# A change to a kernel

A Trainium2 kernel in raw Bass. Each change is traced through the code before it is run; then its result is given, and at the end why.

## The inputs

From the reference program:

~~~python
D_MODEL = 2048
BATCH = 1
SEQ = 256
DEPTH = 2
GRID_W = 64
N_MIXERS = 2
HEAD_DIM = 128
A_HEADS = 16
A_KV_HEADS = 4
ROPE_THETA = 10000.0
A_Q_BLOCK = 128
A_QKV_WIDTH = (A_HEADS + 2 * A_KV_HEADS) * HEAD_DIM
B_GROUPS = ((128, 1), (512, 4), (2048, 16))
B_HEADS_PER_GROUP = 8
B_Q_BLOCK = 64
B_WIDTH = len(B_GROUPS) * B_HEADS_PER_GROUP * HEAD_DIM
B_QKV_WIDTH = 3 * B_WIDTH
REL_BUCKETS = 32
REL_MAX_DISTANCE = 1024
D_FF = 5632
CONV_WIDTH = 3
EPS = 1e-6
NEG_INF = -1e30
N_A_LAYERS = (DEPTH + 1) // 2
N_B_LAYERS = DEPTH // 2
N_MIXERS_2 = 4
GROUP_WIDTH = D_MODEL // N_MIXERS_2
MIX_WIDTH = N_MIXERS_2 * GROUP_WIDTH
N_HEADS = GROUP_WIDTH // HEAD_DIM
Q_BLOCK = 128
RMS_EPS = 1e-6
NEG_INF_2 = -1e30
CMP_LEN = 32
CMP_STRIDE = 16
CMP_HIDDEN = HEAD_DIM
SEL_LEN = 64
SEL_TOPN = 16
WINDOW = 512
FORCED_BONUS = 1e6
MLA_Q_RANK = 384
MLA_KV_RANK = 128
MLA_NOPE = 128
MLA_ROPE = 64
MLA_V = 128
IN_WIDTH = sum(width for _, width in IN_SPLITS)
_drawn_inputs = setup_inputs
def setup_inputs(seed=0):
    out = dict(first_inputs(seed))
    for name, value in second_inputs(seed + 1).items():
        if name != "x":
            out[name + "_2"] = value
    return out
def setup_inputs(seed=0):
    import zlib
    import numpy as np
    out = dict(_drawn_inputs(seed))
    spreads = {}
    factors = {'a_q_gain': 8.0,
     'a_k_gain': 8.0,
     'mix_norm': 6.259,
     'conv_b': 3.063,
     'post_norm_g_2': 2.674,
     'nsa_cmp_pos_k_2': 55.004,
     'nsa_cmp_pos_v_2': 7.559,
     'mla_q_norm_g_2': 8.0,
     'mla_kv_norm_g_2': 8.0}
    for name, (base, spread) in spreads.items():
        noise = np.random.default_rng([zlib.crc32(name.encode()), seed]).standard_normal(out[name].shape)
        drawn = base * np.exp(spread * noise) if base else spread * noise
        out[name] = jnp.asarray(drawn.astype(out[name].dtype))
    for name, factor in factors.items():
        out[name] = (out[name] * factor).astype(out[name].dtype)
    return out
~~~

## The kernel

This version passes the check below. Parts that the changes do not touch are left out, as marked.

~~~python
from contextlib import ExitStack
import concourse.bass as bass
import numpy as np
from concourse import mybir
F32 = mybir.dt.float32
F32R = mybir.dt.float32r
ALU = mybir.AluOpType
ACT = mybir.ActivationFunctionType
AX_X = mybir.AxisListType.X
P = 128
TB = 2
S = TB * P
# ... lines 13 to 109 left out
def make_core(nc, w, ctx):
# ... lines 111 to 118 left out
    c.psum = ctx.enter_context(nc.psum_tensor("bank", [P, 8, 512], F32))
    c.bank = [c.psum[:, i, :] for i in range(8)]
# ... lines 121 to 128 left out
    c.spare = nc.alloc_sbuf_tensor_at("spare", [P, 2 * KT * S], F32, offset=nc.sbuf_base - 8 * KT * S)
# ... lines 130 to 187 left out
def three(pe, out, lh, ll, rh, rl, start, stop, skip=False):
    pe.matmul(out, lh, rh, start=start, stop=False, skip_group_check=skip)
    pe.matmul(out, lh, rl, start=False, stop=False, skip_group_check=skip)
    return pe.matmul(out, ll, rh, start=False, stop=stop, skip_group_check=skip)
def wide_high(c, pe, u, banks, k0):
    pe.wait_ge(c.w_high, u + 1)
    wh = split_view(c, u)[0]
    for i in range(2):
        for k in range(8):
            pe.matmul(banks[:, i, :], wh[:, k, i * P:(i + 1) * P], c.h[:, k0 + k, :, :].rearrange("p a n -> p (a n)"),
                      start=k0 + k == 0, stop=False, skip_group_check=True)
def wide_low(c, pe, u, banks, k0):
    pe.wait_ge(c.w_low, u + 1)
    wl = split_view(c, u)[1]
    for i in range(2):
        for k in range(8):
            ins = pe.matmul(banks[:, i, 0:S], wl[:, k, i * P:(i + 1) * P], c.hh[:, k0 + k, :],
                            start=False, stop=k0 + k == KT - 1, skip_group_check=True)
# ... lines 206 to 213 left out
def stage(c, keep=False):
    st = ExitStack()
    c.stages += 1
    tag = f"st{c.stages}_"
    def sb(name, shape, dt=F32):
        return st.enter_context(c.nc.sbuf_tensor(tag + name, shape, dt))
    before, c.sems = c.sems, ExitStack()
# ... lines 221 to 240 left out
class Boundary:
# ... lines 242 to 312 left out
    def idle_products(self, pe, n):
        c = self.c
        pe.wait_ge(c.o_squared, 8 * self.leaves() + 4)
        for _ in range(n):
            pe.matmul(self.bank(1, 0), c.hh[:, 0, 0:P], c.h[:, 1, :, :].rearrange("p a n -> p (a n)"), start=True, stop=True,
                      skip_group_check=True)
# ... lines 319 to 414 left out
        after, ahead = self.sums(dve, 0), self.sums(dve, 1)
# ... lines 416 to 445 left out
    def enter_pe(self, pe, s):
        if self.kind == "post":
            if s == 0:
                self.idle_products(pe, 13)
# ... lines 450 to 527 left out
class Tables:
    STEPS = 6
    def __init__(self, c, consts, scratch, sem):
        self.c, self.consts, self.scratch = c, consts, scratch
        self.small_rows = c.spare[0:68, 0:2 * P].rearrange("k (i p) -> k i p", i=2)
        self.conv_rows = c.spare[0:2 * FFC, 256:256 + 8 * P].rearrange("k (i a p) -> k i a p", i=2, a=4)
        self.table = c.spare[0:33, 1280:1280 + B_GROUPS * B_HEADS]
        self.hot = c.spare[0:33, 1536:1536 + B_GROUPS * 2 * S].rearrange("r (g n) -> r g n", g=B_GROUPS)
        self.bias_rows = c.spare[0:2 * CHUNKS, 4608:4608 + P]
        self.rows = c.spare[0:B_HEADS, 3072:3072 + B_GROUPS * 2 * S].rearrange("h (g n) -> h g n", g=B_GROUPS)
# ... lines 538 to 568 left out
        c, bank = self.c, self.c.bank[7]
# ... lines 570 to 589 left out
        c, bank = self.c, self.c.bank[7]
# ... lines 591 to 622 left out
        self.before, self.scalar, self.vector, self.jobs = None, {}, {}, {}
def qkv_product(c, consts, n_groups, per_group, take, loads, make_side):
# ... lines 625 to 628 left out
    with st:
# ... lines 630 to 632 left out
        first_in, first_high, first_low, eps_set = (sem(x) for x in ("first_in", "first_high", "first_low", "eps_set"))
# ... lines 634 to 636 left out
        side = make_side(sb, sem, taken, bound)
        own, turned, cleared = (sem(x) for x in ("own", "turned", "cleared"))
        jobs = [(g, job) for g in range(n_groups) for job in side.jobs.get(g, ())]
        first_late = n_groups - (1 if side.lag < per_group else 2)
        assert all(len(side.jobs.get(g, ())) <= 4 for g in range(first_late))
        left = {}
        block = st.enter_context(c.nc.Block())
        def group_before(j):
            g, rest = divmod(j - side.lag, per_group)
            return g - 1 if rest == 0 else -1
        def take_group(dve, g):
            dve.wait_ge(c.w_used, u0 + (g + 1) * per_group)
            bound.await_root(dve)
            for t in range(TB):
                take(dve, g, c.bank[4 + 2 * (g % 2) + t], t, bound).then_inc(taken, 1)
        @block.sync
        def _(sp):
            x = c.w["x"][0].rearrange("(t p) d -> p t d", p=P)
            def load_group(g):
                sp.dma_start(c.x[:, :, g * 512:(g + 1) * 512], x[:, :, g * 512:(g + 1) * 512]).then_inc(c.x_loaded[g], 16)
            sp.dma_start(c.ident[:, :], consts["ident"]).then_inc(g_loaded, 16)
            sp.dma_start(gain_rows[:, :], c.w["mix_norm"].rearrange("l (k p) -> (l k) p", p=P)).then_inc(g_loaded, 16)
            load_group(0)
            for i in range(2):
                sp.dma_start(first_raw[:, 2 * i:2 * i + 2, :], c.units[0][:, 2 * i:2 * i + 2, :]).then_inc(
                    c.arrived[0] if i else first_in, 16)
            for g in range(1, 4):
                load_group(g)
                load_unit(c, sp, g)
            load_unit(c, sp, 4)
            preload(c, sp, loads)
            for j in range(n):
                load_unit(c, sp, u0 + j + RAW)
        @block.scalar
        def _(act):
            def side_work(g):
                if g in side.scalar:
                    side.scalar[g](act)
            def take_jobs(group):
                for i, (g, job) in enumerate(jobs):
                    if g == group:
                        act.wait_ge(turned, i + 1)
                        take_job(act, job, c.bank[i % 4]).then_inc(cleared, 1)
            for name, at in (("ffn_norm", GAIN_FFN), ("pre_norm_g_2", GAIN_PRE)):
                act.dma_start(late_rows[at - GAIN_FFN:at - GAIN_FFN + 2 * KT, :],
                              c.w[name].rearrange("l (k p) -> (l k) p", p=P)).then_inc(late_loaded, 16)
            act.dma_start(late_rows[GAIN_END - GAIN_FFN:GAIN_END - GAIN_FFN + KT, :],
                          c.w["final_norm"].rearrange("(k p) -> k p", p=P)).then_inc(late_loaded, 16)
            act.wait_ge(eps_set, 1)
            act.activation(c.stat[:, 5, 0:1], c.eps[:, 0:1], ACT.Copy)
            act.wait_ge(g_taken, 1)
            for i in range(2):
                bound.high(act, 0, i)
                act.wait_ge(c.arrived[0] if i else first_in, 16)
                act.activation(c.high[0][:, halves[i]], c.raw[0][:, halves[i]], ACT.Copy).then_inc(c.w_high if i else first_high, 1)
            bound.high(act, 1)
            split_high(c, act, u0 + 1)
            bound.high(act, 2)
            for j in range(n):
                if j < n - 1:
                    split_high(c, act, u0 + j + AHEAD)
                if j == 0:
                    bound.high(act, 3)
                if j in (1, 2):
                    bound.square(act, 2 * j - 2)
                    bound.square(act, 2 * j - 1)
                if j == 3:
                    bound.root(act)
                if j % per_group == 0:
                    side_work(j // per_group - 1)
                take_jobs(group_before(j))
            side_work(n_groups - 1)
            for g in range(first_late, n_groups):
                take_jobs(g)
        @block.vector
        def _(dve):
            chain = Chain(dve, own)
            def side_work(g, i):
                if g in side.vector and 0 <= i < len(side.vector[g]):
                    if i == 0:
# ... lines 717 to 722 stand in the diff
            dve.wait_ge(g_taken, 1)
            for i in range(2):
                bound.low(dve, 0, i)
                dve.wait_ge(c.w_high if i else first_high, 1)
                dve.tensor_tensor(c.low[0][:, halves[i]], c.raw[0][:, halves[i]], c.high[0][:, halves[i]].bitcast(F32),
                                  ALU.subtract).then_inc(c.w_low if i else first_low, 1)
            bound.low(dve, 1)
            split_low(c, dve, u0 + 1)
            bound.low(dve, 2)
            for j in range(n):
                if j == 1:
                    bound.low(dve, 3)
                if j == 3:
                    dve.wait_ge(late_turned, 1)
                    dve.tensor_copy(c.gain[:, GAIN_FFN:], c.bank[2][:, 0:5 * KT]).then_inc(late_taken, 1)
                    dve.wait_ge(late_taken, 1)
                    first = c.gain[:, GAIN_PRE:GAIN_PRE + KT]
                    dve.tensor_tensor(first, first, c.gain[:, GAIN_END:GAIN_END + KT], ALU.mult)
                if j < n - 1:
                    split_low(c, dve, u0 + j + AHEAD)
                if j == 2:
                    bound.stats(dve)
                    side.before(chain)
                side_work(j // per_group - 1, j % per_group - side.wait)
                if j % per_group == per_group - 1:
                    take_group(dve, j // per_group)
            for i in range(len(side.vector.get(n_groups - 1, ()))):
                side_work(n_groups - 1, i)
            left[n_groups - 1] = chain.n
        @block.tensor
        def _(pe):
            def transposes(group):
                for i, (g, job) in enumerate(jobs):
                    if g == group:
                        pe.wait_ge(taken, 2 * (g + 1))
                        if left[g]:
                            pe.wait_ge(own, left[g])
# ... lines 760 to 768 stand in the diff
                for k in range(2):
                    kt = 4 * (u - u0) + k0 + k
                    for t in range(TB):
                        ins = three(pe, c.bank[4 + t][:, :], c.hh[:, kt, t * P:(t + 1) * P], c.hl[:, kt, t * P:(t + 1) * P],
                                    wh[:, k0 + k, :], wl[:, k0 + k, :], kt == 0, False)
                return ins
            pe.wait_ge(first_low, 1)
            first_products(u0, 0)
            pe.wait_ge(g_taken, 1)
            bound.turn(pe, 2)
            pe.wait_ge(c.w_low, 1)
            first_products(u0, 2).then_inc(c.w_used, 1)
            pe.wait_ge(c.w_low, 2)
            bound.await_chunks(pe, 4)
            first_products(u0 + 1, 0)
            bound.turn(pe, 3)
            first_products(u0 + 1, 2).then_inc(c.w_used, 1)
            for g in range(n_groups):
                if g >= 2:
                    pe.wait_ge(taken, 2 * (g - 1))
                if g == 1:
                    pe.wait_ge(late_taken, 1)
                for q in range(0 if g else 2, per_group):
                    u = u0 + g * per_group + q
                    if g == 0 and q == 3:
                        pe.wait_ge(late_loaded, 48)
                        pe.transpose(c.bank[2][:, 0:5 * KT], late_rows[:, :], c.ident[0:5 * KT, 0:5 * KT]).then_inc(late_turned, 1)
                    transposes(group_before(g * per_group + q))
                    pe.wait_ge(c.w_low, u + 1)
                    if g == 0:
                        bound.await_chunks(pe, 4 * q)
                    wh, wl = split_view(c, u)
                    for t in range(TB):
                        out = c.bank[4 + 2 * (g % 2) + t][:, :]
                        for k in range(4):
                            kt = 4 * q + k
                            ins = three(pe, out, c.hh[:, kt, t * P:(t + 1) * P], c.hl[:, kt, t * P:(t + 1) * P],
                                        wh[:, k, :], wl[:, k, :], kt == 0, kt == KT - 1)
                    ins.then_inc(c.w_used, 1)
            for g in range(first_late, n_groups):
                transposes(g)
    c.u0 += n
def out_product(c, per_group, bound=None):
    st, sb, sem = stage(c)
    u0 = c.u0
    n = 4 * per_group
    if bound:
        bound.unit = [u0 + (g + 1) * per_group - 1 for g in range(4)]
    with st:
        block = st.enter_context(c.nc.Block())
        def group_before(j, lag):
            g, rest = divmod(j - lag, per_group)
            return g - 1 if rest == 0 and g >= 1 else None
        @block.sync
        def _(sp):
            load_steps(c, sp, n)
        @block.scalar
        def _(act):
            split_high(c, act, u0 + 1)
            for j in range(n):
                if bound and group_before(j, 1) is not None:
                    bound.high(act, group_before(j, 1))
                if bound and group_before(j, 2) is not None:
                    bound.square(act, group_before(j, 2))
                if j < n - 1:
                    split_high(c, act, u0 + j + AHEAD)
        @block.vector
        def _(dve):
            def take(g):
                dve.wait_ge(c.w_used, u0 + (g + 1) * per_group)
                for t in range(TB):
                    cols = c.x[:, t, g * 512:(g + 1) * 512]
                    dve.tensor_tensor(cols, c.bank[SUM_BANK[g] + t], cols, ALU.add)
            split_low(c, dve, u0 + 1)
            for j in range(n):
                g = group_before(j, 0)
                if g is not None:
                    if bound:
                        bound.take(dve, g)
                    else:
# ... lines 849 to 856 left out
        def _(pe):
# ... lines 858 to 873 left out
def ffn(c, layer, enter, leave, scratch=None):
    st, sb, sem = stage(c)
    with st:
# ... lines 877 to 897 left out
        u0, _, slabs, _ = parts[-1]
# ... lines 899 to 901 left out
        def _(sp):
            for u0, s0, slabs, _ in parts:
# ... lines 904 to 906 left out
        def _(act):
# ... lines 908 to 960 left out
        def _(dve):
# ... lines 962 to 1029 left out
        def _(pe):
# ... lines 1031 to 1067 left out
def turn_stage(c, jobs):
    st, sb, sem = stage(c)
    with st:
# ... lines 1071 to 1073 left out
        def _(pe):
# ... lines 1075 to 1079 left out
        def _(act):
# ... lines 1081 to 1085 left out
def attention(c, units, joint=False, make_tables=None):
# ... lines 1087 to 1091 left out
    with st:
# ... lines 1093 to 1104 left out
        if tables:
            @block.sync
            def _(sp):
# ... lines 1108 to 1116 left out
        def _(pe):
# ... lines 1118 to 1165 left out
        def _(dve):
# ... lines 1167 to 1240 left out
        def _(act):
# ... lines 1242 to 1364 left out
class MixerB:
# ... lines 1366 to 1374 left out
    def run(self, enter, leave):
# ... lines 1376 to 1378 left out
        st, _, sem = stage(c)
        with st:
# ... lines 1381 to 1388 left out
            def _(sp):
                self.sync(sp)
            @block.scalar
            def _(act):
                self.scalar(act)
            @block.vector
            def _(dve):
                self.vector(dve)
            @block.tensor
            def _(pe):
# ... lines 1399 to 1615 left out
        bank, slot = 4 + 2 * (m % 2), self.slot(m)
# ... lines 1617 to 1684 left out
        before = self.out_step(s - 1)
# ... lines 1686 to 1711 left out
class Hybrid:
# ... lines 1713 to 1825 left out
    def run(self, ends, out):
# ... lines 1827 to 1830 left out
        st, _, sem = stage(c, keep=True)
# ... lines 1832 to 1837 left out
        with st:
# ... lines 1839 to 1846 left out
            def _(sp):
# ... lines 1848 to 1856 left out
            def _(act):
# ... lines 1858 to 1862 left out
            def _(dve):
# ... lines 1864 to 1870 left out
            def _(pe):
# ... lines 1872 to 1992 left out
    def pe_heads(self, pe, s):
# ... lines 1994 to 2010 left out
        for it in self.heads:
            b = it.n % 2
            if it.value_at == s:
# ... lines 2014 to 2019 left out
                if it.kind == "cmp":
                    ins = pe.matmul(half, it.value(0), self.prob_t[0:N_CMP, b, 0:S], start=it.first, stop=it.last,
                                    skip_group_check=True)
                else:
                    pe.matmul(half, it.value(0), self.prob_t[:, b, 0:S], start=it.first, stop=False,
                              skip_group_check=True)
                    ins = pe.matmul(half[:, P:S], it.value(1), self.prob_t[:, b, 2 * P:3 * P], start=False,
                                    stop=it.last, skip_group_check=True)
# ... lines 2028 to 2056 left out
    def pe_jobs(self, pe, s):
        c, bank = self.c, self.c.bank[3]
# ... lines 2059 to 2125 left out
        if s == F0 + 10:
            begin(17)
            pe.wait_ge(self.rotated, 5)
            pe.matmul(bank[0:H2, 0:S], self.f[:, 2, 1, :], self.strict[:, P:3 * P], start=True, stop=False,
                      skip_group_check=True)
            pe.matmul(bank[0:H2, 0:P], self.f[:, 2, 0, :], self.strict[:, 0:P], start=False, stop=True,
                      skip_group_check=True).then_inc(self.jobs, 1)
# ... lines 2133 to 2154 left out
        bank = 4 + 2 * (n % 2)
# ... lines 2156 to 2172 left out
        c, bank = self.c, self.c.bank[3]
# ... lines 2174 to 2303 left out
        bank = 4 + 2 * (n % 2)
# ... lines 2305 to 2400 left out
        c, bank = self.c, self.c.bank[3]
# ... lines 2402 to 2471 left out
def scoped(c, outer, tag):
    def sb(name, shape, dt=F32):
        return outer.enter_context(c.nc.sbuf_tensor(f"{tag}_{name}", shape, dt))
# ... lines 2475 to 2570 left out
~~~

## The check

Each version is built for the chip and then run in the instruction-level simulator with its race detector on. The run must end, and the outputs must be finite and agree with the reference within bounds. A version can fail by a data race, a semaphore race, a deadlock, NaN or inf, wrong values, a read of memory that it has not written, or a refusal by the build. The simulator fills memory that was never written with NaN and refuses most reads of bytes that still belong to an earlier tile.

## Change 1, to the kernel above

~~~diff
--- before.py
+++ after.py
@@ -717,6 +717,7 @@
                         dve.wait_ge(taken, 2 * (g + 1))
                     side.vector[g][i](chain)
                 left[g] = chain.n
+            dve.memset(c.spare[:, 0:512], 0.0)
             dve.memset(c.eps[:, :], EPS).then_inc(eps_set, 1)
             dve.wait_ge(g_turned, 1)
             dve.tensor_copy(c.gain[:, 0:2 * KT], c.bank[6][:, 0:2 * KT]).then_inc(g_taken, 1)
@@ -760,9 +761,17 @@
                         if i >= 4:
                             pe.wait_ge(cleared, i - 3)
                         transpose_job(c, pe, job, c.bank[i % 4]).then_inc(turned, 1)
+            def idle_products(n):
+                for _ in range(n):
+                    pe.matmul(c.bank[7][:, :], c.h[:, 0, 0, 0:P], c.h[:, 0, :, :].rearrange("p a n -> p (a n)"), start=True, stop=True,
+                              skip_group_check=True)
+            pe.wait_ge(eps_set, 1)
+            idle_products(4)
             pe.wait_ge(g_loaded, 32)
             pe.transpose(c.bank[6][:, 0:2 * KT], gain_rows[:, :], c.ident[0:2 * KT, 0:2 * KT]).then_inc(g_turned, 1)
+            idle_products(6)
             bound.turn(pe, 0)
+            idle_products(9)
             bound.turn(pe, 1)
             def first_products(u, k0):
                 wh, wl = split_view(c, u)
~~~

### Trace

1. Hunks, in order.
- Hunk 1 (vector queue) adds `dve.memset(c.spare[:, 0:512], 0.0)`: 2048 bytes per partition, just before the `c.eps` memset that increments `eps_set`.
- Hunk 2 (tensor queue) adds a local `idle_products(n)`. Its stationary operand is `c.h[:, 0, 0, 0:P]`, its moving operand is `c.h[:, 0, :, :]` (512 columns), and its output is `c.bank[7]`. It adds `pe.wait_ge(eps_set, 1)`, then 4 products before `g_loaded`, 6 after the gain transpose, and 9 between `bound.turn(pe, 0)` and `bound.turn(pe, 1)`.

2. Is the memset on the bytes that the products read? `c.spare` starts at `nc.sbuf_base - 8 * KT * S`. With KT = 2048/128 = 16 and S = 256 that is 32768 bytes, and `2 * KT * S` fp32 elements fill 32768 bytes. `c.h` is indexed [P, KT, 2, S], also 16 * 2 * 256 * 4 = 32768 bytes. If `c.h` is the last tensor allocated before `spare`, columns 0:512 are exactly `c.h[:, 0, :, :]`. Its allocation is in left-out lines, so the alias fits but is not proved; the added code makes sense only with it.

3. Does `eps_set` cover the memset? The increment sits on the following DVE instruction. The Trainium skill's VectorE page says that the next op does not start until the pipe empties, yet it warns that this is no data-visibility fence for a same-engine read. The reader here is PE, behind the completion of the second memset on a strict FIFO engine. The first memset is 512 columns and precedes it, so this handoff is reasonable. ACT's existing `act.wait_ge(eps_set, 1)` still wants 1, and there is one increment: no semaphore trouble.

4. Deadlock? The two memsets wait for nothing printed, so PE leaves `eps_set` at once. The `g_turned` chain that follows is unchanged. No cycle arises.

5. Operand shapes: stationary [128,128], moving [128,512], output [128,512] fp32, 2048 bytes, one bank. This is the form of the `Boundary.idle_products` matmul with another row of `c.h`. The memset writes through an F32 name; whether the builder objects to that alias is not shown.

6. Does bank 7 clash? The gain transpose uses bank 6, first products use banks 4 and 5, and jobs use `c.bank[i % 4]`. Group 1 reaches bank 7 later, through t = 1: 4 + 2 + 1 = 7, with `kt == 0` as start, after the idle products on the same PE queue. The banks of `bound.turn` are left out, so a clash there cannot be judged.

7. Who else writes `c.h[:, 0]` in this stage? Scalar runs `act.wait_ge(g_taken, 1)` and then `bound.high(act, 0, i)` for i = 0, 1; vector runs `bound.low(dve, 0, i)`. The consumer `first_products(u0, 0)` has kt = 0 and 1 and reads `c.hh[:, kt, ...]` and `c.hl[:, kt, ...]` after only `pe.wait_ge(first_low, 1)`. That increment follows `bound.low(dve, 0, 0)`. So row 0 of the high and low parts must be written by the first half of group 0; `c.hh` and `c.hl` serve as the two halves of `c.h`, as the wide and narrow products pair them.

8. Are the idle reads ordered before those writes?
- First 4: the gain transpose follows on PE, MATMULs complete in program order, then `g_turned` and `g_taken` lead to ACT. Ordered.
- Next 6: they precede `bound.turn(pe, 0)`, whose output group 0 needs. Ordered if `high` waits on that turn.
- Last 9: they come after `bound.turn(pe, 0)`. ACT needs `g_taken`, already obtainable, and the turned group 0. Nothing printed makes ACT or DVE wait for these products; they carry no `then_inc`, and PE waits for nothing between `bound.turn(pe, 0)` and them.

9. Could `bound.high(act, 0, 0)` wait for `bound.turn(pe, 1)` instead, which would close this? Its body is left out. The per-group calls `high(0)`, `high(1)`, `high(2)` against turns 0, 1, 2 point to a wait on its own group. Nine 512-column products last microseconds, cold about 427 ns each, so ACT's write to row 0 overlaps PE's reads of the same bytes.

10. The values in bank 7 are discarded, so numbers may survive; the unordered read and write remain. The forecast is a data race on `c.h[:, 0]` between the nine idle products and the group 0 writes by ACT, then DVE. Lesser risks are an unseen builder check on the aliased zeroing and a bank 7 use by the turns.

Verdict before the run: it fails with a data race (chance of passing: 14 in 100).

### Result

The version read memory that it had not written, or went out of bounds.

~~~text
RuntimeError: Attempt to read data for sbuf tensor h (id: 20) accessed memory that's potentially conflicting with
  - spare_54 (line 129, 
~~~

## Trying a fix

The simulator refuses a read through `h` (id 20) because its bytes conflict with `spare_54`, allocated at line 129; the rest of the message is cut. Change 1's `dve.memset(c.spare[:, 0:512], 0.0)` writes those bytes under the spare name, and the first `idle_products(4)` then reads them as `c.h[:, 0]`. Step 2 assumed that sharing an address suffices. A repair can write the operands through `c.h` itself. A zeroed `c.bank[7]` copied into `c.h` does so in the tensor's own dtype. Step 8's race would likely follow on row 0: the nine products have no order against group 0's writes. Row `KT - 1` belongs to group 3, whose `bound.turn(pe, 3)` comes after every idle product.

~~~diff
--- before.py
+++ after.py
@@ -718,6 +718,8 @@
                     side.vector[g][i](chain)
                 left[g] = chain.n
-            dve.memset(c.spare[:, 0:512], 0.0)
             dve.memset(c.eps[:, :], EPS).then_inc(eps_set, 1)
+            dve.memset(c.bank[7][:, :], 0.0).then_inc(eps_set, 1)
+            dve.wait_ge(eps_set, 2)
+            dve.tensor_copy(c.h[:, KT - 1, :, :].rearrange("p a n -> p (a n)"), c.bank[7][:, :]).then_inc(eps_set, 1)
             dve.wait_ge(g_turned, 1)
             dve.tensor_copy(c.gain[:, 0:2 * KT], c.bank[6][:, 0:2 * KT]).then_inc(g_taken, 1)
@@ -764,7 +766,7 @@
             def idle_products(n):
                 for _ in range(n):
-                    pe.matmul(c.bank[7][:, :], c.h[:, 0, 0, 0:P], c.h[:, 0, :, :].rearrange("p a n -> p (a n)"), start=True, stop=True,
+                    pe.matmul(c.bank[7][:, :], c.h[:, KT - 1, 0, 0:P], c.h[:, KT - 1, :, :].rearrange("p a n -> p (a n)"), start=True, stop=True,
                               skip_group_check=True)
-            pe.wait_ge(eps_set, 1)
+            pe.wait_ge(eps_set, 3)
             idle_products(4)
             pe.wait_ge(g_loaded, 32)
~~~

The operands are now written under the name that reads them, and `eps_set` at 3 orders the copy before the products. ACT's wait for 1 still counts the eps memset, and the later increments follow it on the same queue. Group 3's writes should wait for a turn behind the products. Bank 7 is handed to PE after the copy has read it. The remaining risks are a left-out use of row `KT - 1` or of bank 7, and the copy's output dtype. Chance of passing: 80 in 100.

The patched version passed the check.

The run confirms that operands written and read as `c.h` pass; the patched version was not run on a chip. The patch removes the read under another name, which the check refuses; it meets that rule and mends no wrong result on a chip. No run tested row 0 alone, so the move to `KT - 1` is not proven necessary; its order against group 3's writes rests on left-out bodies, as does the dtype of `h`. Given up: PE's first products now also await the copy into row `KT - 1`.

## Why change 1 failed

The rule that decides the case is in the stated check: most reads of bytes that belong to one tensor under another's name are refused, and the products' reads are among them. `pe.wait_ge(eps_set, 1)` orders the memset and the read, but a wait does not change the owner.

Before the change, the printed lines of this stage read `c.hh` and `c.hl` behind waits for the split written by `bound.high` and `bound.low`, and wrote nothing through `c.spare`.

On a chip. Only the checker objects to this; by the code and the pages no harm to the result on a chip follows (not run).

The trace in hindsight. Step 2 claimed only that the addresses fit, and the message bears the overlap out; it did not say that this suffices, as the text before the patch has it, but neither did it ask which tensor owns the bytes. Step 5 raised the name and left it open: "whether the builder objects to that alias is not shown"; step 10 then kept it as a lesser risk. The stated check already said that most reads of bytes belonging to another tile are refused, and both names stand in the diff.

Step 10, resting on steps 8 and 9, forecast a race on row 0 as the failure, and the run reported another fault. No run decided the race: the refusal came with the read itself, and the patched version moves the products to row `KT - 1`. The pass therefore neither confirms nor refutes that race.

Step 9's 427 ns is the Trainium skill's cold bf16 figure from the TensorE page, while the dtype of `h` is not printed.

To carry over. When a change fills memory through an overlapping tensor so that another instruction may read it, check that the write and the read use the same tensor name, since a semaphore between them does not satisfy the ownership check.
